# A change to a kernel

A Trainium2 kernel in raw Bass. Each change is traced through the code before it is run; then its result is given, and at the end why.

## The inputs

From the reference program:

~~~python
D_MODEL = 1024
BATCH = 1
SEQ = 1024
DEPTH = 1
DEC_BATCH = 1
DEC_SEQ = 256
PAST_LEN = 128
N_META = 16
HEAD_DIM = 64
N_HEADS = 8
N_KV_HEADS = 2
Q_PER_KV = N_HEADS // N_KV_HEADS
ATTN_W = N_HEADS * HEAD_DIM
KV_W = N_KV_HEADS * HEAD_DIM
REC_W = D_MODEL // 2
REC_BLOCKS = 8
REC_BW = REC_W // REC_BLOCKS
MIX_W = ATTN_W + REC_W
IN_COLS = ATTN_W + 2 * KV_W + 2 * REC_W
CONV_W = 4
CONV_LEFT = 2
RG_C = 8.0
WINDOW = 128
ATTN_BLK = 128
ROT_DIM = HEAD_DIM // 4
ROPE_THETA = 500000.0
N_GROUPS = 4
EXP_PER_GROUP = 8
N_EXPERTS = N_GROUPS * EXP_PER_GROUP
TOP_K = 2
D_EXPERT = D_MODEL // 2
MOE_BLK = 256
EPS = 1e-6
kernel_name = 'hymba_rglru_swa_hier_moe_encoder'
~~~

The reference program's inputs, by name, type and shape:

~~~text
x_prompt: float32 [1, 1024, 1024]
x_sample: float32 [1, 256, 1024]
meta_tokens: float32 [16, 1024]
ln_mix_g: float32 [1, 1024]
w_in: float32 [1, 1024, 1792]
conv_w: float32 [1, 4, 512]
conv_b: float32 [1, 512]
w_rgate_fwd: float32 [1, 8, 64, 64]
b_rgate_fwd: float32 [1, 512]
w_igate_fwd: float32 [1, 8, 64, 64]
b_igate_fwd: float32 [1, 512]
lam_fwd: float32 [1, 512]
w_rgate_bwd: float32 [1, 8, 64, 64]
b_rgate_bwd: float32 [1, 512]
w_igate_bwd: float32 [1, 8, 64, 64]
b_igate_bwd: float32 [1, 512]
lam_bwd: float32 [1, 512]
attn_sink: float32 [1, 8]
g_attn_out: float32 [1, 512]
g_rec_out: float32 [1, 512]
w_out: float32 [1, 1024, 1024]
ln_ffn_g: float32 [1, 1024]
w_router_grp: float32 [1, 1024, 4]
b_router_grp: float32 [1, 4]
w_router_exp: float32 [1, 1024, 32]
b_router_exp: float32 [1, 32]
w_exp_gate: float32 [1, 32, 1024, 512]
w_exp_up: float32 [1, 32, 1024, 512]
w_exp_down: float32 [1, 32, 512, 1024]
ln_final_g: float32 [1024]
~~~

## The kernel

This version passes the check below. Parts that the changes do not touch are left out, as marked.

~~~python
from contextlib import ExitStack, contextmanager
import numpy as np
import concourse.bass as bass
from concourse import mybir
F32 = mybir.dt.float32
F32R = mybir.dt.float32r
I32 = mybir.dt.int32
U32 = mybir.dt.uint32
ALU = mybir.AluOpType
ACT = mybir.ActivationFunctionType
AX = mybir.AxisListType
P = 128
D = 1024
META = 16
SEQS = (1024, 256)
REAL = sum(SEQS)
NB = REAL // P
COLS = META + REAL
KD = D // P
HEADS = 8
HD = 64
ATTN = HEADS * HD
REC = 512
FT = REC // P
FTILES = 14
NCH = 3
CH = COLS // NCH
BANK = 512
EXP = 32
FE = 512
EPS = 1e-6
NEG = -1e30
RING = 2
WIN = 3 * P
KEYS = WIN + META
# ... lines 36 to 46 left out
ROWS = REAL + P
ROUT = 40
def done(t):
# ... lines 50 to 56 left out
        def sem(name):
            made.append(ctx.enter_context(nc.semaphore(name)))
            return made[-1]
# ... lines 60 to 65 left out
def encoder(nc, a, out):
    top = ExitStack()
    with top:
        def sem(name):
            return top.enter_context(nc.semaphore(name))
        def dram(name, shape, dt):
            return nc.dram_tensor(name, shape, dt, kind="Internal").ap()
        h2_dram = dram("h2_dram", [ROWS, D], F32)
# ... lines 74 to 78 left out
        def keep(name, shape, dt=F32):
            return top.enter_context(nc.sbuf_tensor(name, shape, dt))
# ... lines 81 to 84 left out
        with ExitStack() as mixer:
            at = {}
            def mk(name, shape, dt=F32):
                at[name] = -(-nc.sbuf_base // 32) * 32
                return mixer.enter_context(nc.sbuf_tensor(name, shape, dt))
# ... lines 90 to 102 left out
            ps = mixer.enter_context(nc.psum_tensor("ps", [P, 8, BANK], F32))
# ... lines 104 to 106 left out
            last = mix(nc, mixer, sem, block, at, ps, a, (k_pre, v_pre), q_pre, rec, rstd_rec, wo_hi, wo_lo, k_dram, v_tok, v_meta,
                       ident, eps_t, iota_e, counts, h2_dram, u_dram, list_dram)
            make_table, store_table = plan(nc, mixer, sem, block, planned, counts, table_dram)
            experts(nc, mixer, sem, block, at, ps, a, last, ident, eps_t, table, table_in, make_table, store_table, list_dram, u_dram, h2_dram, late_dram, out)
def project(nc, sem, a, feat, k_pre, v_pre, ident, eps_t, iota_e, list_dram, h2_dram, u_dram, late_dram):
    with ExitStack() as ctx:
        def sb(name, shape, dt=F32):
            return ctx.enter_context(nc.sbuf_tensor(name, shape, dt))
        XT = FT
        xr = sb("xr", [P, FT, XRW])
        h_hi = sb("h_hi", [P, KD, COLS], F32R)
        h_lo = sb("h_lo", [P, KD, COLS], F32R)
# ... lines 119 to 136 left out
        ssq = [sb(f"ssq{s}", [P, 1]) for s in range(RING)]
        rms = [sb(f"rms{s}", [P, 1]) for s in range(RING)]
        rstd = [sb(f"rstd{s}", [P, 1]) for s in range(RING)]
        ps = ctx.enter_context(nc.psum_tensor("pj", [P, 8, BANK], F32))
# ... lines 141 to 156 left out
        x_turned = sem("x_turned")
# ... lines 158 to 182 left out
        def rows(t):
# ... lines 184 to 193 left out
        def _(sp):
            sp.dma_start(ident[:, :], a["ident"]).then_inc(consts_in, 16)
            sp.dma_start(g_bc, a["ln_mix_g"][0].partition_broadcast(P)).then_inc(consts_in, 16)
            def load_x(t, s):
                sp.wait_ge(xn_done, free(t))
                src = a["meta"] if isinstance(t, int) and t == 0 else a["x"][bass.ds(t * P - P, P), :]
                sp.dma_start(x_in[s][0:rows(t), :], src).then_inc(x_arrived[s], 16)
# ... lines 201 to 207 left out
            sp.dma_start(h2_dram[REAL:ROWS, :], zeros).then_inc(fill_dma, 16)
# ... lines 209 to 228 left out
        def _(pool):
# ... lines 230 to 233 left out
            pool.iota(spare, pattern=[[0, 2 * LINE]], base=REAL, channel_multiplier=1).then_inc(fills, 1)
        @block.scalar
        def _(act):
# ... lines 237 to 242 left out
            def norm(t, s, round_):
                n = rows(t)
                act.wait_ge(x_arrived[s], 16 * (round_ + 1))
                act.wait_ge(x_turned, free(t))
                act.activation(xn[s][0:n, :], x_in[s][0:n, :], ACT.Square, accum_out=ssq[s][0:n, :]).then_inc(squared, 1)
                act.wait_ge(squared, t + 1)
                act.activation(rms[s][0:n, :], ssq[s][0:n, :], ACT.Sqrt, bias=eps_t[0:n, :], scale=1.0 / D).then_inc(rms_done, 1)
            def hi(t, s):
                n = rows(t)
                act.wait_ge(x_turned, done(t))
                act.activation(h_hi[:, :, bass.ds(col(t), n)],
                               tr[s].rearrange("p b (k c) -> p (b k) c", c=P)[:, :, 0:n], ACT.Copy).then_inc(h_hi_done, 1)
            def split_w(f, s, round_):
# ... lines 256 to 260 left out
                act.activation(w_hi[s][:, :, :], w_raw[s][:, :, :], ACT.Copy).then_inc(w_hi_done, 1)
            def evacuate(f, s, c, put):
                act.wait_ge(proj_done, NCH * f + c + 1 + 2 * NCH)
                put(ps[:, (NCH * s + c) % 2, :], c).then_inc(proj_out, 1)
# ... lines 265 to 296 left out
            for c in range(NCH):
                for f in range(2):
                    n = 2 * c + f
                    act.wait_ge(proj_done, n + 1 + 2 * NCH)
                    put_xr(f)(ps[:, FIRST_BANKS[c][f], :], c).then_inc(proj_out, 1)
# ... lines 302 to 345 left out
        def _(dve):
# ... lines 347 to 355 left out
            def norm(t, s):
                n = rows(t)
                dve.wait_ge(rms_done, t + 1)
                dve.reciprocal(rstd[s][0:n, :], rms[s][0:n, :]).then_inc(rstd_done, 1)
                dve.wait_ge(rstd_done, t + 1)
                dve.scalar_tensor_tensor(out=xn[s][0:n, :], in0=x_in[s][0:n, :], scalar=rstd[s][0:n, :],
                                         in1=g_bc[0:n, :], op0=ALU.mult, op1=ALU.mult).then_inc(xn_done, 1)
            def lo(t, s):
                n = rows(t)
                dve.wait_ge(h_hi_done, done(t))
                dst = bass.ds(col(t), n)
                dve.tensor_tensor(h_lo[:, :, dst], tr[s].rearrange("p b (k c) -> p (b k) c", c=P)[:, :, 0:n],
                                  h_hi[:, :, dst].bitcast(F32), ALU.subtract).then_inc(h_lo_done, 1)
            def split_w(f, s):
                dve.wait_ge(w_hi_done, done(f))
                dve.tensor_tensor(w_lo[s][:, :, :], w_raw[s][:, :, :], w_hi[s][:, :, :].bitcast(F32),
                                  ALU.subtract).then_inc(w_lo_done, 1)
# ... lines 373 to 422 left out
            dve.wait_ge(conv_done, FT + 1)
# ... lines 424 to 454 left out
        def _(pe):
            pe.sem_inc(x_turned, RING)
# ... lines 457 to 459 left out
            def turn(t, s):
                n = rows(t)
                pe.wait_ge(xn_done, done(t))
                pe.wait_ge(h_lo_done, free(t))
                for k in range(KD):
                    mm = pe.transpose(tr[s][:, k // 4, (k % 4) * P:(k % 4) * P + n], xn[s][0:n, k * P:(k + 1) * P],
                                      ident[0:n, 0:n])
                mm.then_inc(x_turned, 1)
            def third(s, c, bank, ks=range(KD)):
                cols = slice(c * CH, (c + 1) * CH)
                for k in ks:
                    for n, (w, h) in enumerate(((w_hi, h_hi), (w_hi, h_lo), (w_lo, h_hi))):
                        mm = pe.matmul(ps[:, bank, 0:CH], w[s][:, k, :], h[:, k, cols],
                                       start=(k == 0 and n == 0), stop=(k == KD - 1 and n == 2))
                if ks[-1] == KD - 1:
                    mm.then_inc(proj_done, 1)
            def tile(f, s):
                pe.wait_ge(w_lo_done, done(f))
# ... lines 478 to 480 left out
            def gate_products(k, d):
                pe.wait_ge(gates_in, 16 * k + 16)
                pe.wait_ge(conv_done, k + 2)
                for bank, g, read in ((ps_r, 2 * d, r_done), (ps_i, 2 * d + 1, i_done)):
                    pe.wait_ge(read, 2 * k + d + 1)
                    for c in range(3):
                        n = min(BANK, RW - c * BANK)
                        mm = pe.matmul(bank[:, c, 0:n], gates[:, g, :], one(xr, k, c * BANK, c * BANK + n),
                                       start=True, stop=True)
                    mm.then_inc(gates_done, 1)
# ... lines 491 to 493 left out
            for c in range(NCH):
                for f in range(2):
                    for ks in (range(0, KD // 2), range(KD // 2, KD)):
# ... lines 497 to 499 left out
                        pe.wait_ge(h_lo_done, done(LAST_ROWS[c]))
                        pe.wait_ge(w_lo_done, done(f))
# ... lines 502 to 511 left out
def keys(nc, sem, a, k_pre, v_pre, yg, k_dram, v_tok, v_meta, wo_hi, wo_lo, rstd_rec, ident, eps_t):
    with ExitStack() as ctx:
        def sb(name, shape, dt=F32):
            return ctx.enter_context(nc.sbuf_tensor(name, shape, dt))
# ... lines 516 to 520 left out
        k_hi = sb("k_hi", [P, META + P + REAL + P], F32R)
        k_lo = sb("k_lo", [P, META + P + REAL + P], F32R)
        k_sin = sin
        v_small = sb("v_small", [META, P])
        square = sb("square", [P, FT, REAL])
        g_out = sb("g_out", [P, KD])
        wo_raw = sb("wo_raw", [P, KD, D])
        rms_r = sb("rms_r", [P, NB])
        ssq_r = sb("ssq_r", [P, NB])
        ps_k = ctx.enter_context(nc.psum_tensor("ps_k", [P, 3, BANK], F32))
        ps_v = ctx.enter_context(nc.psum_tensor("ps_v", [P, 3, BANK], F32))
        ps_s = ctx.enter_context(nc.psum_tensor("ps_s", [P, BANK], F32))
        ps_m = ctx.enter_context(nc.psum_tensor("ps_m", [P, BANK], F32))
# ... lines 534 to 554 left out
        columns = ((slice(0, META), slice(0, META)), (slice(META + P, META + P + REAL), slice(META, COLS)))
        block = ctx.enter_context(nc.Block())
        @block.sync
        def _(sp):
# ... lines 559 to 571 left out
            for part, (k, done) in enumerate(((k_hi, k_hi_done), (k_lo, k_lo_done))):
                sp.wait_ge(done, 1)
                for g in range(2):
                    for rows in (slice(0, HD), slice(HD, P)):
                        sp.dma_start(k_dram[rows, g, part, :].bitcast(F32), k[g * HD:(g + 1) * HD, :].bitcast(F32)).then_inc(k_stored, 16)
# ... lines 577 to 579 left out
        def _(pool):
            pool.memset(v_meta[:, :], 0.0).then_inc(cleared, 1)
            pool.memset(ones[:, :], 1.0).then_inc(cleared, 1)
            for t in (k_hi, k_lo):
                for lo in (META, META + P + REAL):
# ... lines 585 to 590 left out
        def _(pe):
            pe.transpose(ps_m[0:META, 0:P], v_pre[:, 0:META], ident[:, :]).then_inc(v_turned, 1)
            for b in range(NB):
                mm = pe.transpose(ps_v[:, b // 4, (b % 4) * P:(b % 4 + 1) * P],
                                  v_pre[:, META + b * P:META + (b + 1) * P], ident[:, :])
            mm.then_inc(v_turned, 1)
            pe.wait_ge(swap_in, 16)
            for c in range(NCH):
                mm = pe.matmul(ps_k[:, c, 0:CH], swap[:, :], k_pre[:, c * CH:(c + 1) * CH], start=True, stop=True)
            mm.then_inc(k_swapped, 1)
            pe.wait_ge(cleared, 4)
            for ft in range(FT):
                pe.wait_ge(sq_done, ft + 1)
                for b in range(NB):
                    n = ft * NB + b
                    mm = pe.matmul(ps_s[:, n:n + 1], square[:, ft, b * P:(b + 1) * P], ones[:, :], start=True, stop=True)
            mm.then_inc(ss_done, 1)
        @block.scalar
        def _(act):
            act.wait_ge(v_turned, 1)
            act.activation(v_small[:, :], ps_m[0:META, 0:P], ACT.Copy).then_inc(v_out, 1)
            act.wait_ge(v_turned, 2)
            act.activation(v_tok[:, P:(NB + 1) * P], ps_v[:, :, :].rearrange("p b c -> p (b c)")[:, 0:REAL], ACT.Copy)
            for ft in range(FT):
                act.activation(square[:, ft, :], yg[:, ft, META:COLS], ACT.Square).then_inc(sq_done, 1)
            act.wait_ge(k_summed, 1)
            for dst, src in columns:
                ins = act.activation(k_hi[:, dst], k_cos[:, src], ACT.Copy)
            ins.then_inc(k_hi_done, 1)
            act.wait_ge(g_out_in, 16)
            for k in range(KD):
                act.wait_ge(wo_in[k], 16)
                act.activation(wo_hi[:, k, :], wo_raw[:, k, :], ACT.Copy, scale=g_out[:, k:k + 1]).then_inc(wo_hi_done, 1)
# ... lines 624 to 626 left out
        def _(dve):
# ... lines 628 to 636 left out
            for dst, src in columns:
                ins = dve.tensor_tensor(k_lo[:, dst], k_cos[:, src], k_hi[:, dst].bitcast(F32), ALU.subtract)
            ins.then_inc(k_lo_done, 1)
            for k in range(KD):
                if k == KD // 2:
                    dve.wait_ge(ss_done, 1)
                    dve.tensor_reduce(ssq_r[:, :], ps_s[:, 0:FT * NB].rearrange("p (f b) -> p b f", b=NB), AX.X,
                                      ALU.add).then_inc(ss_summed, 1)
                dve.wait_ge(wo_hi_done, k + 1)
                dve.scalar_tensor_tensor(out=wo_lo[:, k, :], in0=wo_raw[:, k, :], scalar=g_out[:, k:k + 1],
                                         in1=wo_hi[:, k, :].bitcast(F32), op0=ALU.mult, op1=ALU.subtract)
# ... lines 648 to 650 left out
def mix(nc, ctx, sem, block, at, ps, a, spare, q_pre, rec, rstd_rec, w_hi, w_lo, k_dram, v_tok, v_meta, ident, eps_t, iota_e,
        counts, h2_dram, u_dram, list_dram):
    def sb(name, shape, dt=F32):
        at[name] = -(-nc.sbuf_base // 32) * 32
        return ctx.enter_context(nc.sbuf_tensor(name, shape, dt))
# ... lines 656 to 667 left out
    a_hi = sb("a_hi", [P, FT, P], F32R)
    a_lo = sb("a_lo", [P, FT, P], F32R)
    r_hi = sb("rec_hi", [P, FT, P], F32R)
    r_lo = sb("rec_lo", [P, FT, P], F32R)
    xh = [sb(f"xh{s}", [P, D]) for s in range(RING)]
    g_ffn = sb("g_ffn", [P, D])
# ... lines 674 to 677 left out
    before = sb("before_sb", [P, P])
# ... lines 679 to 681 left out
    u = spare[0][:, 0:D]
# ... lines 683 to 697 left out
    u_t = spare[1][:, 0:D].rearrange("p (k c) -> p k c", c=P)
# ... lines 699 to 722 left out
    ps_sc = [ps[:, s, :] for s in range(2)]
    ps_t = [ps[:, 2 + s, :] for s in range(2)]
    ps_y = [ps[:, 4 + s, :] for s in range(2)]
    ps_o = ps[:, 6, :]
    ps_x = ps[:, 7, :]
    waited = sem("m_waited")
# ... lines 729 to 789 left out
    CHUNK = 4 * FE
    places = dict(w_gate=at["feat"] + FT * COLS * 4, w_up=at["k_win00"], w_down=at["k_win00"] + 2 * CHUNK * 4)
# ... lines 792 to 794 left out
    def take_waits(eng):
        eng.sem_inc(waited, 1)
    def run(eng, step, peeled=2):
# ... lines 798 to 809 left out
    group_rows = ((slice(0, HD), slice(0, 4)), (slice(HD, P), slice(4, 8)))
# ... lines 811 to 814 left out
    def half(i):
        return slice(i * BANK, (i + 1) * BANK)
    @block.sync
    def _(sp):
        def tables(t, s):
            sp.dma_start(mask[s][:, :], a["masks"][bass.ds(t, 1), :, :].rearrange("o p c -> (o p) c")).then_inc(tables_in[s], 16)
            sp.dma_start(cos[s][:, :], a["cos"][:, bass.ds(META + t * P, P)]).then_inc(tables_in[s], 16)
            sp.dma_start(sin[s][:, :], a["sin"][:, bass.ds(META + t * P, P)]).then_inc(tables_in[s], 16)
        def load_x(t, s):
            sp.dma_start(xh[s][:, :], a["x"][bass.ds(t * P, P), :]).then_inc(x_in[s], 16)
        def swap_q(t):
            for own, other in ROTATED:
                sp.dma_start(q_alt[own:own + TURN, :].rearrange("p (h c) -> p h c", c=P),
                             q_pre[other:other + TURN, :, bass.ds(META + t * P, P)]).then_inc(q_swapped, 16)
# ... lines 829 to 854 left out
        def outer(b, s):
            if isinstance(b, int) and b == NB - 1:
                sp.wait_ge(y_read, 4 * b + 6)
                sp.dma_start(h2_dram[b * P:b * P + P, :], xh[s][:, :]).then_inc(h2_out, 16)
                sp.wait_ge(u_done, b + 1)
            else:
                sp.wait_ge(u_done, b + 1)
                sp.dma_start(h2_dram[bass.ds(b * P, P), :], xh[s][:, :]).then_inc(h2_out, 16)
            sp.dma_start(u_dram[bass.ds(b * P, P), :], u[:, :]).then_inc(u_out, 16)
# ... lines 864 to 886 left out
    def _(pool):
        def keys(s, dst, src, done):
            for g in range(2):
                pool.dma_start(k_win[s][g][:, :, dst], k_dram[:, g, :, src]).then_inc(done, 16)
        def window(t, s):
# ... lines 892 to 894 left out
            keys(s, slice(0, WIN), bass.ds(META + t * P, WIN), keys_in[s])
# ... lines 896 to 902 left out
        def rope_cos(t, s):
            pool.wait_ge(tables_in[s], tables_of(t, s))
            pool.wait_ge(q_lo_done, t + 1)
            pool.tensor_tensor(q_cos[:, :].rearrange("p (h c) -> p h c", c=P), q_pre[:, :, bass.ds(META + t * P, P)],
                               cos[s][:, :].unsqueeze(1).to_broadcast([P, 4, P]), ALU.mult).then_inc(q_cos_done, 1)
        def attn(t, s):
# ... lines 909 to 916 left out
            pool.tensor_tensor(r_lo[:, :, :], rec[:, :, bass.ds(t * P, P)], r_hi[:, :, :].bitcast(F32),
                               ALU.subtract).then_inc(r_lo_done, 1)
        def place(b, s):
# ... lines 920 to 922 left out
            for j in range(2):
                pool.tensor_copy(entry[j][s][:, 0:1].bitcast(I32), token[:, bass.ds(b, 1)]).then_inc(token_done, 1)
# ... lines 925 to 927 left out
            for j in range(2):
                pool.indirect_dma_start(list_dram, bass.IndirectOffsetOnAxis(ap=addr[s][:, j:j + 1], axis=0),
# ... lines 930 to 937 left out
        for s in range(RING):
            keys(s, slice(WIN, KEYS), slice(0, META), k_meta_in[s])
        run(pool, step)
    @block.tensor
    def _(pe):
        pe.sem_inc(av_done, 1)
        pe.sem_inc(logits_done, 1)
        def scores(t, s, heads):
# ... lines 946 to 950 left out
            for h in heads:
                pe.wait_ge(scaled, HEADS * t + h + 1)
                for part in range(2):
                    mm = pe.matmul(ps_sc[h % 2][:, 0:KEYS], q_parts[:, h, :], k_win[s][h // 4][:, part, :],
                                   start=(part == 0), stop=(part == 1))
                mm.then_inc(scored, 1)
        def turn_probs(t, heads):
            for h in heads:
# ... lines 959 to 961 left out
                for j in range(3):
                    mm = pe.transpose(ps_t[h % 2][:, j * P:(j + 1) * P], probs[:, h, j * P:(j + 1) * P], ident[:, :])
                mm.then_inc(turned, 1)
# ... lines 965 to 968 left out
        def times_v(t):
            pe.wait_ge(meta_out, t + 1)
            pe.matmul(ps_o[:, :], meta_t[:, :], v_meta[:, :], start=True, stop=False, skip_group_check=True)
            for h in range(HEADS):
                pe.wait_ge(pt_out, HEADS * t + h + 3)
                for j in range(3):
                    last = h == HEADS - 1 and j == 2
                    mm = pe.matmul(ps_o[:, h * HD:(h + 1) * HD], probs_t[:, h, j * P:(j + 1) * P],
                                   v_tok[:, bass.ds(t * P + j * P + (h // 4) * HD, HD)], start=False, stop=last,
                                   skip_group_check=True)
            mm.then_inc(av_done, 1)
        def turn_u(b, i, s):
# ... lines 981 to 983 left out
            for k in range(4):
                mm = pe.transpose(ps_t[1 - i][:, k * P:(k + 1) * P], xh[s][:, (4 * i + k) * P:(4 * i + k + 1) * P], ident[:, :])
            mm.then_inc(u_turned, 1)
        def route(b):
# ... lines 988 to 991 left out
            for k in range(KD):
                if k % 4 == 0:
                    pe.wait_ge(u_t_out, 2 * b + 3 + k // 4)
                mm = pe.matmul(ps_x[:, 0:ROUT], u_t[:, k, :], router[:, k, :], start=(k == 0), stop=(k == KD - 1))
            mm.then_inc(logits_done, 1)
        def turn_attn(b):
            pe.wait_ge(ao_done, b + 2)
            for k in range(FT):
                mm = pe.transpose(ps_t[0][:, k * P:(k + 1) * P], attn_o[:, k * P:(k + 1) * P], ident[:, :])
            mm.then_inc(ao_turned, 1)
        def out_product(b, part, i, ks=range(FT)):
            x_hi, x_lo, k0 = ((r_hi, r_lo, FT), (a_hi, a_lo, 0))[part]
# ... lines 1004 to 1008 left out
            for k in ks:
                for n, (x, w) in enumerate(((x_hi, w_hi), (x_hi, w_lo), (x_lo, w_hi))):
                    mm = pe.matmul(ps_y[i][:, :], x[:, k, :], w[:, k0 + k, half(i)],
                                   start=(k == 0 and n == 0), stop=(k == FT - 1 and n == 2))
            if ks[-1] == FT - 1:
                mm.then_inc(y_done, 1)
# ... lines 1015 to 1063 left out
    def _(act):
# ... lines 1065 to 1071 left out
        def sink_and_rec(t):
# ... lines 1073 to 1077 left out
            act.activation(r_hi[:, :, :], rec[:, :, bass.ds(t * P, P)], ACT.Copy).then_inc(r_hi_done, 1)
        def probs_out(t, heads):
            for h in heads:
# ... lines 1081 to 1083 left out
                act.activation(probs_t[:, h, :], ps_t[h % 2][:, 0:WIN], ACT.Copy).then_inc(pt_out, 1)
        def meta_copy(t):
            act.wait_ge(meta_turned, t + 1)
            act.activation(meta_t[:, :], ps_o[:, 0:P], ACT.Copy).then_inc(meta_out, 1)
        def u_out_of_psum(b, i):
            act.wait_ge(logits_done, b + 1)
            act.wait_ge(u_turned, 2 * b + i + 1)
            act.activation(u_t[:, 4 * i:4 * i + 4, :], ps_t[1 - i][:, :].rearrange("p (k c) -> p k c", c=P), ACT.Copy
# ... lines 1092 to 1097 left out
        def q_split(t):
            act.wait_ge(q_summed, t + 1)
            act.wait_ge(scored, HEADS * t) if not isinstance(t, int) or t > 0 else None
            for rows, heads in group_rows:
                ins = act.activation(q_parts[rows, heads, :], q_cos[rows, :].rearrange("p (h c) -> p h c", c=P), ACT.Copy)
# ... lines 1103 to 1112 left out
        def attn_split(b):
            act.wait_ge(y_done, 4 * b) if not isinstance(b, int) or b > 0 else None
            act.wait_ge(ao_turned, b + 1)
            act.activation(a_hi[:, :, :], ps_t[0][:, :].rearrange("p (k c) -> p k c", c=P), ACT.Copy).then_inc(a_hi_done, 1)
        def h2_rms(b, s):
# ... lines 1118 to 1124 left out
            act.activation(rms_h[:, :], ssq_h[:, :], ACT.Sqrt, bias=eps_t[:, :], scale=1.0 / D).then_inc(rms_h_done, 1)
# ... lines 1126 to 1156 left out
    def _(dve):
# ... lines 1158 to 1172 left out
        def split_q(t):
            dve.wait_ge(q_hi_done, t + 1)
            for (own, heads), (other, _) in (group_rows, group_rows[::-1]):
                ins = dve.tensor_tensor(q_parts[other, heads, :], q_cos[own, :].rearrange("p (h c) -> p h c", c=P),
                                        q_parts[own, heads, :].bitcast(F32), ALU.subtract)
# ... lines 1178 to 1203 left out
        def route(b):
# ... lines 1205 to 1224 left out
            then(dve.tensor_tensor(ediff[:, :], etop[:, 1:2], etop[:, 0:1], ALU.subtract))
# ... lines 1226 to 1245 left out
        def attn_split(b):
            dve.wait_ge(a_hi_done, b + 1)
            dve.wait_ge(y_done, 4 * b) if not isinstance(b, int) or b > 0 else None
            dve.tensor_tensor(a_lo[:, :, :], ps_t[0][:, :].rearrange("p (k c) -> p k c", c=P), a_hi[:, :, :].bitcast(F32),
                              ALU.subtract).then_inc(a_lo_done, 1)
# ... lines 1251 to 1254 left out
        def residual(b, s, part, i):
# ... lines 1256 to 1260 left out
            factor = rstd_rec[:, bass.ds(b, 1)] if part == 0 else rstd_a[:, 0:1]
            dve.wait_ge(y_done, 4 * b + 2 * part + i + 1)
            dve.scalar_tensor_tensor(out=xh[s][:, half(i)], in0=ps_y[i][:, :], scalar=factor, in1=xh[s][:, half(i)],
# ... lines 1264 to 1344 left out
            if t is not None and has_next(t):
                split_q(t + 1)
        rope_q(0, 0)
        split_q(0)
        dve.wait_ge(sink_in, 16)
        dve.wait_ge(cleared, 4)
        run(dve, step)
# ... lines 1352 to 1358 stand in the diff
    ones = sb("p_ones", [P, EXP])
    n_col = sb("n_col", [P, 1])
    table = sb("table", [1, MAXBLK * FIELDS], I32)
    set_up = sem("p_set_up")
    table_in = sem("p_table_in")
    @block.gpsimd
    def _(pool):
# ... lines 1366 to 1369 left out
def plan(nc, ctx, sem, block, planned, counts, table_dram):
    ones, n_col, set_up, table, table_in = planned
    def sb(name, shape, dt=F32):
        return ctx.enter_context(nc.sbuf_tensor(name, shape, dt))
# ... lines 1374 to 1386 left out
    def make_table(dve):
# ... lines 1388 to 1402 left out
        then(dve.tensor_tensor(offset[:, :], n_col[:, :], n_blocks[:, :], ALU.subtract))
# ... lines 1404 to 1419 left out
def experts(nc, ctx, sem, block, at, ps, a, last, ident, eps_t, table, table_in, make_table, store_table, list_dram, u_dram, h2_dram, late_dram, out):
    KG, KDN = 4, 2
    CHUNK = KG * FE
    raws, raw_in, mixed = last
    def sb(name, shape, dt=F32):
        return ctx.enter_context(nc.sbuf_tensor(name, shape, dt))
    def over(name, shape, offset, dt=F32):
# ... lines 1427 to 1429 left out
    yg_at, q_at, window_at = at["feat"], at["feat"] + FT * COLS * 4, at["k_win00"]
    raw_g, raw_u, raw_d = (raws[w] for w in ("w_gate", "w_up", "w_down"))
    g_hi, g_lo = chunks("g_hi", at["wo_hi"]), chunks("g_lo", at["wo_hi"] + 2 * CHUNK * 4)
    u_hi, u_lo = chunks("u_hi", at["wo_lo"]), chunks("u_lo", at["wo_lo"] + 2 * CHUNK * 4)
    d_hi, d_lo = chunks("d_hi", window_at + 4 * CHUNK * 4), chunks("d_lo", yg_at)
    z_late = over("z_late", [P, D], window_at + 6 * CHUNK * 4)[:, :]
    x = over("ex", [P, D], yg_at + 2 * CHUNK * 4)
    lists = over("lists", [P, LINE, 2], q_at + 2 * CHUNK * 4, I32)
    x_hi = over("ex_hi", [P, KD, P], at["g_ffn"], F32R)
    x_lo = over("ex_lo", [P, KD, P], at["v_pre"], F32R)
    y = over("y_sb", [P, D], at["k_pre"])
    silu = over("silu", [P, FE], at["a_hi"])
    hid = over("hid", [P, FE], at["a_lo"])
# ... lines 1443 to 1462 stand in the diff
    g_arrived, u_arrived, d_arrived = (raw_in[w] for w in ("w_gate", "w_up", "w_down"))
    g_hi_done, u_hi_done, d_hi_done = sem("e_g_hi_done"), sem("e_u_hi_done"), sem("e_d_hi_done")
    g_lo_done, u_lo_done, d_lo_done = sem("e_g_lo_done"), sem("e_u_lo_done"), sem("e_d_lo_done")
    g_used, u_used, d_used = sem("e_g_used"), sem("e_u_used"), sem("e_d_used")
    lists_in = sem("e_lists_in")
    first_listed = sem("e_first_listed")
    x0_turned = sem("e_x0_turned")
# ... lines 1470 to 1473 left out
    y_listed = sem("e_y_listed")
    x_in = sem("e_x_in")
    x_turned = sem("e_x_turned")
    x_hi_done = sem("e_x_hi_done")
    x_lo_done = sem("e_x_lo_done")
    silu_done = sem("e_silu_done")
    hid_done = sem("e_hid_done")
    hid_turned = sem("e_hid_turned")
    h_hi_done = sem("e_h_hi_done")
    h_lo_done = sem("e_h_lo_done")
# ... lines 1484 to 1490 stand in the diff
    normed = sem("c_normed")
    stored = sem("c_stored")
# ... lines 1493 to 1503 stand in the diff
    ups = (raw_u, u_hi, u_lo, u_arrived, u_hi_done, u_lo_done, u_used)
    downs = (raw_d, d_hi, d_lo, d_arrived, d_hi_done, d_lo_done, d_used)
    def field(eng, n, c, top):
        at = FIELDS * n + c
        where = slice(at, at + 1) if isinstance(n, int) else bass.ds(at, 1)
        return eng.value_load(table[0:1, where], min_val=0, max_val=top)
    def is_new(eng, m):
# ... lines 1511 to 1514 left out
    def _(sp):
        def load(weights, k, e, c, kind):
            raw, arrived = kind[0], kind[3]
            src = weights[bass.ds(e, 1), :, :].rearrange("o (c p k) f -> c p (o k f)", p=P, k=k)[c]
            sp.dma_start(raw[c][:, :], src).then_inc(arrived[c], 16)
        def load_new(m, weights, k, kind):
            e, new = field(sp, m, 0, EXP - 1), is_new(sp, m)
            lo_done, arrived = kind[5], kind[3]
            for c in range(2):
                sp.wait_ge(lo_done, 2 * m - 1 + c)
                sp.sem_inc(waited_sp, 1)
# ... lines 1526 to 1538 left out
        sp.sem_inc(waited_sp, 1)
        load_new(1, a["w_gate"], KG, gates)
        load_new(1, a["w_up"], KG, ups)
        load_new(2, a["w_gate"], KG, gates)
        load_new(2, a["w_up"], KG, ups)
        load_new(1, a["w_down"], KDN, downs)
        sp.dma_start(g_final[:, :], a["ln_final_g"][0].partition_broadcast(P)).then_inc(g_in, 16)
        most = blocks_less_2(sp)
        with sp.Fori(0, most - 1) as i:
# ... lines 1548 to 1566 stand in the diff
        sp.wait_ge(stored, 16 * NB)
    @block.gpsimd
    def _(pool):
        def copy_list(m, dst, done):
            if isinstance(m, int) and m == 0:
                pool.tensor_copy(dst[:, :], lists[:, 0, :]).then_inc(done, 1)
                return
            col = field(pool, m, 1, LINE - BLKS)
            pool.tensor_copy(dst[:, :], lists[:, bass.ds(col, 1), :].rearrange("p o c -> p (o c)")).then_inc(done, 1)
        def gather(m):
            if isinstance(m, int) and m == 0:
                pool.wait_ge(first_listed, 16)
            else:
                pool.wait_ge(x_in, 16 * m)
                pool.wait_ge(x_turned, m)
                pool.sem_inc(waited, 1)
                copy_list(m, ix_x, x_listed)
                pool.wait_ge(x_listed, m)
            pool.sem_inc(waited, 1)
            pool.indirect_dma_start(x[:, :], None, u_dram, bass.IndirectOffsetOnAxis(ap=ix_x[:, 0:1], axis=0),
                                    bounds_check=REAL - 1, oob_is_err=False).then_inc(x_in, 16)
        def list_y(m):
            if not isinstance(m, int) or m > 0:
                pool.wait_ge(y_added, 16 * m)
                pool.sem_inc(waited, 1)
            copy_list(m, ix_y, y_listed)
        def add_to_h2(m):
            pool.wait_ge(y_out, m + 2)
            pool.sem_inc(waited, 1)
            pool.indirect_dma_start(h2_dram, bass.IndirectOffsetOnAxis(ap=ix_y[:, 0:1], axis=0), y[:, :], None,
                                    compute_op=ALU.add).then_inc(y_added, 16)
# ... lines 1598 to 1604 left out
        list_y(0)
        pool.wait_ge(table_in, 16)
        for m in range(1, 3):
            gather(m)
        most = blocks_less_2(pool)
        with pool.Fori(0, most - 1) as i:
            gather(i + 3)
            add_to_h2(i)
            list_y(i + 1)
        copy_list(most, ix_a, tail_listed)
        copy_list(most + 1, ix_b, tail_listed)
        add_to_h2(most - 1)
# ... lines 1617 to 1623 stand in the diff
        pool.indirect_dma_start(late_dram, bass.IndirectOffsetOnAxis(ap=ix_a[:, 0:1], axis=0), y[:, :], None).then_inc(late_out, 16)
# ... lines 1625 to 1640 stand in the diff
        pe.sem_inc(y_out, 1)
        pe.sem_inc(h_lo_done, 1)
        def turn_x(m):
            pe.wait_ge(x_in, 16 * m + 16)
            if not isinstance(m, int) or m > 0:
                pe.wait_ge(x_lo_done, m)
            for c in range(2):
                for k in range(KG):
                    mm = pe.transpose(ps_x[:, c, k * P:(k + 1) * P], x[:, c * FE + k:(c + 1) * FE:KG], ident[:, :])
                if c == 0 and isinstance(m, int) and m == 0:
                    mm.then_inc(x0_turned, 1)
            mm.then_inc(x_turned, 1)
        def product(ps, n, kind):
            hi, lo, lo_done, used = kind[1], kind[2], kind[5], kind[6]
            for c in range(2):
# ... lines 1656 to 1658 left out
                for k in range(KG):
                    for j, (xs, w) in enumerate(((x_hi, hi), (x_hi, lo), (x_lo, hi))):
                        mm = pe.matmul(ps[:, :], xs[:, c * KG + k, :], w[c][:, k * FE:(k + 1) * FE],
                                       start=(c == 0 and k == 0 and j == 0), stop=(c == 1 and k == KG - 1 and j == 2))
                mm.then_inc(used, 1)
# ... lines 1664 to 1669 left out
            if not isinstance(n, int) or n > 0:
                pe.wait_ge(hid_done, n)
            product(ps_u, n, ups)
        def turn_hid(m):
            pe.wait_ge(hid_done, m + 1)
            pe.wait_ge(h_lo_done, m + 1)
            for c in range(2):
                for k in range(KDN):
# ... lines 1678 to 1694 stand in the diff
        gate(0)
        up(0)
        turn_x(1)
        pe.wait_ge(table_in, 16)
        most = blocks_less_2(pe)
        with pe.Fori(0, most) as i:
            gate(i + 1)
# ... lines 1702 to 1714 stand in the diff
            raw, hi, arrived, hi_done, used = kind[0], kind[1], kind[3], kind[4], kind[6]
            for c in range(2):
                act.wait_ge(arrived[c], 16 * m + 16)
                if not isinstance(m, int) or m > 0:
                    act.wait_ge(used, 2 * m - 1 + c)
                act.activation(hi[c][:, :], raw[c][:, :], ACT.Copy).then_inc(hi_done, 1)
        def split_new(m, kind):
            arrived, hi_done = kind[3], kind[4]
# ... lines 1723 to 1730 left out
        def x_split(m):
            act.wait_ge(x_turned, m + 1)
            act.activation(x_hi[:, :, :], ps_x[:, :, :].rearrange("p b (k c) -> p (b k) c", c=P), ACT.Copy).then_inc(x_hi_done, 1)
# ... lines 1734 to 1738 left out
        def hid_split(m):
            act.wait_ge(hid_turned, m + 1)
            act.activation(h_hi[:, :, :], ps_h[:, :].rearrange("p (k c) -> p k c", c=P), ACT.Copy).then_inc(h_hi_done, 1)
        def y_from_psum(m, ix):
            act.wait_ge(d_used, 2 * m + 2)
            if ix is ix_y:
                act.wait_ge(y_listed, m + 1)
            else:
                act.wait_ge(tail_listed, 2)
                act.wait_ge(y_added, 16 * m)
            act.activation(y[:, :], ps_y[:, :, :].rearrange("p b c -> p (b c)"), ACT.Copy,
                           scale=ix[:, 1:2].bitcast(F32)).then_inc(y_out, 1)
# ... lines 1751 to 1755 left out
        act.activation(x_hi[:, 0:KG, :], ps_x[:, 0, :].rearrange("p (k c) -> p k c", c=P), ACT.Copy).then_inc(x0_hi_done, 1)
        act.wait_ge(x_turned, 1)
        act.activation(x_hi[:, KG:KD, :], ps_x[:, 1, :].rearrange("p (k c) -> p k c", c=P), ACT.Copy).then_inc(x_hi_done, 1)
# ... lines 1759 to 1764 left out
        most = blocks_less_2(act)
        with act.Fori(0, most) as i:
            silu_of(i + 1)
            hid_split(i)
# ... lines 1769 to 1771 left out
            y_from_psum(i, ix_y)
            split_new(i + 1, downs)
        def root(b):
            act.wait_ge(squared, b + 1)
            act.activation(rms[:, b:b + 1], ssq[:, b:b + 1], ACT.Sqrt, bias=eps_t[:, :], scale=1.0 / D).then_inc(rms_done, 1)
        def square_of(b, rows):
            act.wait_ge(squared, b) if b else None
# ... lines 1779 to 1802 stand in the diff
            raw, hi, lo, hi_done, lo_done = kind[0], kind[1], kind[2], kind[4], kind[5]
            for c in range(2):
                dve.wait_ge(hi_done, 2 * m + c + 1)
                dve.tensor_tensor(lo[c][:, :], raw[c][:, :], hi[c][:, :].bitcast(F32), ALU.subtract).then_inc(lo_done, 1)
        def split_new(m, kind):
            hi_done, lo_done = kind[4], kind[5]
            new = is_new(dve, m)
# ... lines 1810 to 1816 left out
        def x_split(m):
            dve.wait_ge(x_hi_done, m + 1)
            dve.tensor_tensor(x_lo[:, :, :], ps_x[:, :, :].rearrange("p b (k c) -> p (b k) c", c=P),
                              x_hi[:, :, :].bitcast(F32), ALU.subtract).then_inc(x_lo_done, 1)
        def hidden(n):
            dve.wait_ge(u_used, 2 * n + 2)
            dve.wait_ge(silu_done, n + 1)
            if not isinstance(n, int) or n > 0:
                dve.wait_ge(hid_turned, n)
            dve.tensor_tensor(hid[:, :], ps_u[:, :], silu[:, :], ALU.mult).then_inc(hid_done, 1)
        def hid_split(m):
            dve.wait_ge(h_hi_done, m + 1)
            dve.tensor_tensor(h_lo[:, :, :], ps_h[:, :].rearrange("p (k c) -> p k c", c=P), h_hi[:, :, :].bitcast(F32),
                              ALU.subtract).then_inc(h_lo_done, 1)
# ... lines 1831 to 1833 left out
        dve.tensor_tensor(x_lo[:, 0:KG, :], ps_x[:, 0, :].rearrange("p (k c) -> p k c", c=P), x_hi[:, 0:KG, :].bitcast(F32),
                          ALU.subtract).then_inc(x0_lo_done, 1)
        dve.wait_ge(x_hi_done, 1)
        dve.tensor_tensor(x_lo[:, KG:KD, :], ps_x[:, 1, :].rearrange("p (k c) -> p k c", c=P), x_hi[:, KG:KD, :].bitcast(F32),
                          ALU.subtract).then_inc(x_lo_done, 1)
# ... lines 1839 to 1842 left out
        hidden(0)
        x_split(1)
        split_new(1, ups)
        most = blocks_less_2(dve)
        with dve.Fori(0, most) as i:
            hid_split(i)
            split_new(i + 2, gates)
            hidden(i + 1)
# ... lines 1851 to 1853 left out
        def last_down(c):
            dve.wait_ge(l_hi_done, c + 1)
            dve.tensor_tensor(g_lo[c][:, :], raw_d[c][:, :], g_hi[c][:, :].bitcast(F32), ALU.subtract).then_inc(l_lo_done, 1)
        def norm(b, rows):
            dve.wait_ge(rms_done, b + 1)
            dve.reciprocal(rstd[:, b:b + 1], rms[:, b:b + 1]).then_inc(rstd_done, 1)
            dve.wait_ge(rstd_done, b + 1)
# ... lines 1861 to 1890 stand in the diff
        w = w.reshape(KD, P, -1)
        q = [np.r_[h * HD:(h + 1) * HD, (h + 4) * HD:(h + 5) * HD] for h in range(4)]
        k, v, *rec = (np.arange(c, c + P) for c in range(ATTN, w.shape[2], P))
        cols = [*rec, *q, k, v]
        return np.stack([w[:, :, c].transpose(1, 0, 2) for c in cols])
    def per_feature(v):
        return v.reshape(FT, P).T
    gates = np.zeros((FT, P, 4, P), f)
    for g, name in enumerate(("w_rgate_fwd", "w_igate_fwd", "w_rgate_bwd", "w_igate_bwd")):
        for ft in range(FT):
# ... lines 1901 to 1904 left out
    router = np.zeros((D, ROUT), f)
# ... lines 1906 to 1923 left out
    last = (SEQS[0] // P - 1, NB - 1)
# ... lines 1925 to 1928 left out
    before = (np.arange(P)[:, None] < np.arange(P)[None, :]).astype(f)
    return {
# ... lines 1931 to 1935 left out
        "vecs": np.stack([per_feature(v) for v in vecs], axis=2),
        "sink": i["attn_sink"],
        "g_out": np.stack([i["g_attn_out"][0].reshape(FT, P), i["g_rec_out"][0].reshape(FT, P)]).reshape(KD, P).T.copy(),
        "w_out": i["w_out"][0].reshape(KD, P, D).transpose(1, 0, 2),
# ... lines 1940 to 1954 left out
def kernel(**inputs):
# ... lines 1956 to 1961 left out
    out = nc.dram_tensor("out", (REAL, D), F32, kind="ExternalOutput").ap()
    encoder(nc, a, out)
    got = run(nc, [{f"in_{n}": v for n, v in arrays.items()}], core_ids=[0]).results[0]["out"]
    return got[0:SEQS[0]][None], got[SEQS[0]:REAL][None]
~~~

## The check

Each version is built for the chip and then run in the instruction-level simulator with its race detector on. The run must end, and the outputs must be finite and agree with the reference within bounds. A version can fail by a data race, a semaphore race, a deadlock, NaN or inf, wrong values, a read of memory that it has not written, or a refusal by the build. The simulator fills memory that was never written with NaN and refuses most reads of bytes that still belong to an earlier tile.

## Change 1, to the kernel above

~~~diff
--- before.py
+++ after.py
@@ -1352,7 +1352,6 @@
     return raws, raw_in, dict(y_done=y_done, y_read=y_read, u_out=u_out, u_done=u_done, h2_out=h2_out, listed=listed, r_lo_done=r_lo_done,
                               logits_done=logits_done, u_t_out=u_t_out)
 PLAN_STEPS = 17
-EARLY = 4
 def plan_tensors(nc, ctx, sem, block):
     def sb(name, shape, dt=F32):
         return ctx.enter_context(nc.sbuf_tensor(name, shape, dt))
@@ -1443,20 +1442,24 @@
     h_hi = over("hid_hi", [P, FT, P], at["rec_hi"], F32R)
     h_lo = over("hid_lo", [P, FT, P], at["rec_lo"], F32R)
     g_final = over("g_final", [P, D], at["attn_o"])
-    z = [t[:, i * D:(i + 1) * D] for t in (*raw_g, *raw_u) for i in range(2)]
+    z = [t[:, i * D:(i + 1) * D] for t in raw_g for i in range(2)]
     z += [over(f"cz{s}", [P, D], at[f"xh{s}"])[:, :] for s in range(2)]
+    z += [t[:, i * D:(i + 1) * D] for t in raw_u for i in range(2)]
+    z_c = x[:, :]
+    l_hi, l_lo = x_hi[:, 0:FT, :], x_lo[:, 0:FT, :]
     z_a = over("z_a", [P, D], at["v_tok"])[:, :]
     z_b = over("z_b", [P, D], at["v_tok"] + D * 4)[:, :]
     ix_x = sb("ix_x", [P, 2], I32)
     ix_y = sb("ix_y", [P, 2], I32)
     ix_a = sb("ix_a", [P, 2], I32)
     ix_b = sb("ix_b", [P, 2], I32)
-    ssq = sb("c_ssq", [P, NB + 2])
-    rms = sb("c_rms", [P, NB + 2])
-    rstd = sb("c_rstd", [P, NB + 2])
+    ssq = sb("c_ssq", [P, NB + 3])
+    rms = sb("c_rms", [P, NB + 3])
+    rstd = sb("c_rstd", [P, NB + 3])
     ps_g, ps_u = ps[:, 0, :], ps[:, 1, :]
     ps_x, ps_y = ps[:, 2:4, :], ps[:, 4:6, :]
     ps_h = ps[:, 6, :]
+    ps_l = ps[:, 0:2, :]
     square = ps_x.rearrange("p b c -> p (b c)")
     waited = sem("e_waited")
     waited_sp = sem("e_waited_sp")
@@ -1484,7 +1487,7 @@
     y_out = sem("e_y_out")
     y_added = sem("e_y_added")
     g_in = sem("c_g_in")
-    z_in = [sem(f"c_z_in{b}") for b in range(NB)]
+    z_in = [sem(f"c_z_in{b}") for b in range(NB // 2)]
     squared = sem("c_squared")
     rms_done = sem("c_rms_done")
     rstd_done = sem("c_rstd_done")
@@ -1493,11 +1496,13 @@
     tail_listed = sem("e_tail_listed")
     a_in = sem("c_a_in")
     b_in = sem("c_b_in")
+    c_in = sem("c_c_in")
+    lh_hi_done = sem("e_lh_hi_done")
+    lh_lo_done = sem("e_lh_lo_done")
     summed = sem("c_summed")
     late_out = sem("c_late_out")
     late_in = sem("c_late_in")
-    a_stored = sem("c_a_stored")
-    b_stored = sem("c_b_stored")
+    late_stored = sem("c_late_stored")
     l_hi_done = sem("e_l_hi_done")
     l_lo_done = sem("e_l_lo_done")
     gates = (raw_g, g_hi, g_lo, g_arrived, g_hi_done, g_lo_done, g_used)
@@ -1548,19 +1553,21 @@
             load_new(i + 3, a["w_gate"], KG, gates)
             load_new(i + 3, a["w_up"], KG, ups)
             load_new(i + 2, a["w_down"], KDN, downs)
+        sp.wait_ge(g_lo_done, 2 * most + 4)
+        sp.sem_inc(waited_sp, 1)
+        sp.wait_ge(y_added, 16 * (most - 1))
+        sp.sem_inc(waited_sp, 1)
+        for b in range(6):
+            sp.dma_start(z[b], h2_dram[b * P:(b + 1) * P, :]).then_inc(z_in[b // 2], 16)
+        sp.wait_ge(u_lo_done, 2 * most + 4)
+        sp.sem_inc(waited_sp, 1)
+        for b in range(6, NB):
+            sp.dma_start(z[b], h2_dram[b * P:(b + 1) * P, :]).then_inc(z_in[b // 2], 16)
         last = field(sp, most + 1, 0, EXP - 1)
         for c in range(2):
             sp.wait_ge(d_lo_done, 2 * most + 1 + c)
             sp.sem_inc(waited_sp, 1)
             load(a["w_down"], KDN, last, c, downs)
-        sp.wait_ge(g_lo_done, 2 * most + 4)
-        sp.sem_inc(waited_sp, 1)
-        sp.wait_ge(u_lo_done, 2 * most + 4)
-        sp.sem_inc(waited_sp, 1)
-        sp.wait_ge(y_added, 16 * most)
-        sp.sem_inc(waited_sp, 1)
-        for b in range(NB):
-            sp.dma_start(z[b], h2_dram[b * P:(b + 1) * P, :]).then_inc(z_in[b], 16)
         for b in range(NB):
             sp.wait_ge(normed, b + 1)
             sp.dma_start(out[b * P:(b + 1) * P, :], z[b]).then_inc(stored, 16)
@@ -1617,7 +1624,9 @@
         pool.wait_ge(tail_listed, 2)
         pool.wait_ge(y_added, 16 * most)
         pool.sem_inc(waited, 1)
-        for ix, rows, done in ((ix_a, z_a, a_in), (ix_b, z_b, b_in)):
+        pool.wait_ge(x_turned, most + 2)
+        pool.sem_inc(waited, 1)
+        for ix, rows, done in ((ix_a, z_a, a_in), (ix_b, z_b, b_in), (ix_y, z_c, c_in)):
             pool.indirect_dma_start(rows, None, h2_dram, bass.IndirectOffsetOnAxis(ap=ix[:, 0:1], axis=0)).then_inc(done, 16)
         pool.wait_ge(y_out, most + 2)
         pool.sem_inc(waited, 1)
@@ -1625,16 +1634,12 @@
         pool.wait_ge(late_out, 16)
         pool.indirect_dma_start(z_late, None, late_dram, bass.IndirectOffsetOnAxis(ap=ix_b[:, 0:1], axis=0)).then_inc(late_in, 16)
         pool.wait_ge(stored, 16 * NB)
-        pool.wait_ge(normed, NB + 1)
-        pool.sem_inc(waited, 1)
-        pool.indirect_dma_start(out, bass.IndirectOffsetOnAxis(ap=ix_a[:, 0:1], axis=0), z_a, None,
-                                bounds_check=REAL - 1, oob_is_err=False).then_inc(a_stored, 16)
-        pool.wait_ge(a_stored, 16)
-        pool.wait_ge(normed, NB + 2)
-        pool.sem_inc(waited, 1)
-        pool.indirect_dma_start(out, bass.IndirectOffsetOnAxis(ap=ix_b[:, 0:1], axis=0), z_b, None,
-                                bounds_check=REAL - 1, oob_is_err=False).then_inc(b_stored, 16)
-        pool.wait_ge(b_stored, 16)
+        for i, (ix, rows) in enumerate(((ix_y, z_c), (ix_a, z_a), (ix_b, z_b))):
+            pool.wait_ge(normed, NB + 1 + i)
+            pool.sem_inc(waited, 1)
+            pool.indirect_dma_start(out, bass.IndirectOffsetOnAxis(ap=ix[:, 0:1], axis=0), rows, None,
+                                    bounds_check=REAL - 1, oob_is_err=False).then_inc(late_stored, 16)
+            pool.wait_ge(late_stored, 16 * i + 16)
         pool.sem_inc(waited, 1)
     @block.tensor
     def _(pe):
@@ -1678,17 +1683,28 @@
                     mm = pe.transpose(ps_h[:, (c * KDN + k) * P:(c * KDN + k + 1) * P],
                                       hid[:, c * 2 * P + k:(c + 1) * 2 * P:KDN], ident[:, :])
             mm.then_inc(hid_turned, 1)
-        def down(m, ready, need, his, los):
+        def down_half(c, ps_out, hs, ls, his, los):
+            for k in range(KDN):
+                for i in range(2):
+                    cols = slice(k * D + i * BANK, k * D + (i + 1) * BANK)
+                    for j, (h, w) in enumerate(((hs, his), (hs, los), (ls, his))):
+                        mm = pe.matmul(ps_out[:, i, :], h[:, c * KDN + k, :], w[c][:, cols],
+                                       start=(c == 0 and k == 0 and j == 0), stop=(c == 1 and k == KDN - 1 and j == 2))
+            return mm
+        def down(m, his, los, between=None):
             pe.wait_ge(h_lo_done, m + 2)
             pe.wait_ge(y_out, m + 1)
             for c in range(2):
-                pe.wait_ge(ready, need + c)
-                for k in range(KDN):
-                    for i in range(2):
-                        cols = slice(k * D + i * BANK, k * D + (i + 1) * BANK)
-                        for j, (h, w) in enumerate(((h_hi, his), (h_hi, los), (h_lo, his))):
-                            mm = pe.matmul(ps_y[:, i, :], h[:, c * KDN + k, :], w[c][:, cols],
-                                           start=(c == 0 and k == 0 and j == 0), stop=(c == 1 and k == KDN - 1 and j == 2))
+                if c == 1 and between is not None:
+                    turn_hid(between)
+                pe.wait_ge(d_lo_done, 2 * m + 1 + c)
+                mm = down_half(c, ps_y, h_hi, h_lo, his, los)
+                mm.then_inc(d_used, 1)
+        def last_down():
+            pe.wait_ge(lh_lo_done, 1)
+            for c in range(2):
+                pe.wait_ge(l_lo_done, c + 1)
+                mm = down_half(c, ps_l, l_hi, l_lo, g_hi, g_lo)
                 mm.then_inc(d_used, 1)
         pe.wait_ge(mixed["u_t_out"], 2 * NB + 2)
         turn_x(0)
@@ -1702,13 +1718,12 @@
             turn_hid(i)
             up(i + 1)
             turn_x(i + 2)
-            down(i, d_lo_done, 2 * i + 1, d_hi, d_lo)
+            down(i, d_hi, d_lo)
         gate(most + 1)
         turn_hid(most)
-        down(most, d_lo_done, 2 * most + 1, d_hi, d_lo)
         up(most + 1)
-        turn_hid(most + 1)
-        down(most + 1, l_lo_done, 1, g_hi, g_lo)
+        down(most, d_hi, d_lo, between=most + 1)
+        last_down()
     @block.scalar
     def _(act):
         def split(m, kind):
@@ -1779,24 +1794,32 @@
             act.activation(square[:, :], rows, ACT.Square, accum_out=ssq[:, b:b + 1]).then_inc(squared, 1)
             root(b)
         def square_z(b):
-            act.wait_ge(z_in[b], 16)
+            act.wait_ge(z_in[b // 2], 32)
             square_of(b, z[b])
+        hid_split(most)
+        for b in range(2):
+            square_z(b)
         silu_of(most + 1)
-        hid_split(most)
         for c in range(2):
             act.wait_ge(d_arrived[c], 16 * most + 32)
             act.wait_ge(g_used, 2 * most + 4)
             act.activation(g_hi[c][:, :], raw_d[c][:, :], ACT.Copy).then_inc(l_hi_done, 1)
+        for b in range(2, 6):
+            square_z(b)
+        act.wait_ge(hid_turned, most + 2)
+        act.wait_ge(u_used, 2 * most + 4)
+        act.activation(l_hi, ps_h[:, :].rearrange("p (k c) -> p k c", c=P), ACT.Copy).then_inc(lh_hi_done, 1)
+        for b in range(6, 8):
+            square_z(b)
         y_from_psum(most, ix_a)
-        for b in range(EARLY):
+        for b in range(8, NB):
             square_z(b)
-        hid_split(most + 1)
-        for b in range(EARLY, NB):
-            square_z(b)
+        act.wait_ge(c_in, 16)
+        square_of(NB, z_c)
         act.wait_ge(summed, 1)
-        square_of(NB, z_a)
+        square_of(NB + 1, z_a)
         act.wait_ge(summed, 3)
-        square_of(NB + 1, z_b)
+        square_of(NB + 2, z_b)
     @block.vector
     def _(dve):
         def split(m, kind):
@@ -1861,30 +1884,33 @@
             dve.scalar_tensor_tensor(out=rows, in0=rows, scalar=rstd[:, b:b + 1], in1=g_final[:, :],
                                      op0=ALU.mult, op1=ALU.mult).then_inc(normed, 1)
         hid_split(most)
+        dve.wait_ge(g_in, 16)
+        for b in range(2):
+            norm(b, z[b])
         last_down(0)
         last_down(1)
-        dve.wait_ge(g_in, 16)
-        for b in range(EARLY // 2):
+        hidden(most + 1)
+        for b in range(2, 5):
             norm(b, z[b])
-        hidden(most + 1)
-        for b in range(EARLY // 2, EARLY):
+        dve.wait_ge(lh_hi_done, 1)
+        dve.tensor_tensor(l_lo, ps_h[:, :].rearrange("p (k c) -> p k c", c=P), l_hi.bitcast(F32), ALU.subtract).then_inc(lh_lo_done, 1)
+        for b in range(5, 8):
             norm(b, z[b])
         dve.wait_ge(a_in, 16)
         dve.wait_ge(y_out, most + 2)
         dve.tensor_tensor(z_a, z_a, y[:, :], ALU.add).then_inc(summed, 1)
-        hid_split(most + 1)
-        for b in range(EARLY, NB - 1):
+        for b in range(8, NB):
             norm(b, z[b])
+        norm(NB, z_c)
+        norm(NB + 1, z_a)
         dve.wait_ge(late_in, 16)
         dve.wait_ge(b_in, 16)
         dve.tensor_tensor(z_b, z_b, z_late, ALU.add).then_inc(summed, 1)
         dve.wait_ge(summed, 2)
         dve.wait_ge(d_used, 2 * most + 4)
-        dve.scalar_tensor_tensor(out=z_b, in0=ps_y[:, :, :].rearrange("p b c -> p (b c)"), scalar=ix_b[:, 1:2].bitcast(F32),
+        dve.scalar_tensor_tensor(out=z_b, in0=ps_l.rearrange("p b c -> p (b c)"), scalar=ix_b[:, 1:2].bitcast(F32),
                                  in1=z_b, op0=ALU.mult, op1=ALU.add).then_inc(summed, 1)
-        norm(NB - 1, z[NB - 1])
-        norm(NB, z_a)
-        norm(NB + 1, z_b)
+        norm(NB + 2, z_b)
 def layouts(i):
     f = np.float32
     def feature_tiles(w):
~~~

### Trace

1. Hunks in order.
- `EARLY` is removed.
- `z` is reordered: raw_g halves are z[0..3], `cz0/cz1` are z[4..5], raw_u halves are z[6..9].
- `z_c` is `x`. `l_hi`/`l_lo` are the first FT slices of `x_hi`/`x_lo`. The statistics tiles grow to NB+3 columns. `ps_l` is banks 0 and 1.
- `z_in` becomes five semaphores, two DMAs each. New semaphores are `c_in`, `lh_hi_done`, `lh_lo_done` and `late_stored`.
- SP: z loads move before the last `w_down` load, and the `y_added` wait drops from `16 * most` to `16 * (most - 1)`.
- Pool: a third gather (`ix_y` into `z_c`) and three ordered output scatters.
- PE: `down_half`, `down(..., between=)`, and `last_down` into `ps_l`.
- ACT and DVE: tail order changed, with norms NB, NB+1 and NB+2.

2. Shapes and indices. raw_g[c] has 2048 columns, so two chunks give four 1024-column z tiles. 4 + 2 + 4 = 10 = NB. The last norm uses column NB+2 = 12 of 13. The three small tiles grow 12 bytes in total. `l_hi` is [P, 4, P], matching `ps_h` with four k slices, and `h[:, c * KDN + k, :]` reaches index 3. These fit.

3. `z_in[b // 2]`: two loads give 32, and ACT waits for 32. The Trainium skill's DMA page says intermediate counts do not identify landed bytes; here 32 is the full sum of both loads, so both tiles have landed.

4. Can `square_z(0)` overwrite `ps_x` (banks 2, 3) while DVE still reads it in `x_split(most + 1)`? ACT first runs `hid_split(most)`, waiting for `hid_turned >= most + 1`. PE issues `turn_hid(most)` after `gate(most + 1)`, whose products read `x_hi` and `x_lo`. The gate's wait lines are left out, but that product needs the finished `x_lo`. With the wait that use implies, the read is over. No later `turn_x` exists.

5. Is `x_hi` free when `l_hi` is written? ACT waits `u_used >= 2 * most + 4`, which is the second chunk of `up(most + 1)`, and the gate product is ahead of it on PE. Matmuls complete in program order per the Trainium skill's TensorE page. DVE writes `l_lo` after `lh_hi_done`, hence after the same point. Both overlays are closed.

6. Banks 0 and 1 in `last_down`. PE waits `lh_lo_done`. That follows `lh_hi_done`, which waits `hid_turned >= most + 2`, which needs `hid_done` from `hidden(most + 1)`. That op read bank 1 and waited for `silu_done`, the reader of bank 0. Both readers are done. The final DVE read waits `d_used >= 2 * most + 4`, exactly the last increment.

7. `down(most, between=most + 1)`. Chunk 0 runs, then transposes go to bank 6, then chunk 1 accumulates in banks 4 and 5. The transposes touch a different bank, so no has_written bit of the sum is cleared. `turn_hid(most + 1)` waits `h_lo_done >= most + 2`: one seed plus most + 1 splits, met by `hid_split(most)`, after which bank 6 is free. `h_hi`/`h_lo` keep block `most`, since the last split goes elsewhere.

8. Deadlock around the tail. DVE `norm(0)`, `norm(1)` need ACT squares 0 and 1, which need SP's first loads, which need `g_lo_done` from the DVE loop and `most - 1` adds. DVE then needs `l_hi_done`. ACT needs `silu_of(most + 1)`, from `gate(most + 1)`, and the last `w_down`, which SP loads after `u_lo_done` and `d_lo_done` from the loop. `hidden(most + 1)` needs `up(most + 1)`, which stands before `down` on PE. PE's `turn_hid` then proceeds, ACT writes `l_hi`, and DVE writes `l_lo`. ACT squares 6 and 7, then `y_from_psum(most)` with `d_used 2 * most + 2`. DVE's norms 5..7 need only squares before that. No cycle.

9. `z_c` on `x`: Pool waits `x_turned >= most + 2`, the last `turn_x`, before the gather. It also waits `y_added >= 16 * most`. `ix_y` still holds list `most - 1`, set by the loop's final `list_y(most - 1)`. ACT waits `c_in`; DVE follows through `rms_done`. Closed.

10. Values for tokens shared among blocks. Scatter order is c, a, b. c holds h2 after `most` adds. a adds its y. b adds `z_late` and its own product. A token in two blocks is finally written by the later one, and `late_stored` waits order the three scatters. Every row of block `most - 1` is overwritten in `out` after `stored >= 16 * NB`. Stale z rows therefore do not survive.

11. Now the lowered wait. SP runs `sp.wait_ge(y_added, 16 * (most - 1))` and then `sp.dma_start(z[b], h2_dram[b * P:(b + 1) * P, :])`. Pool's loop issues adds 0 to most - 2. After it, `add_to_h2(most - 1)` issues an indirect DMA into `h2_dram` with `compute_op=ALU.add`. Take most = 20: SP needs 304, add 19 raises the count from 304 to 320. Does another wait order add 19 against the loads?

12. SP's other waits are `g_lo_done >= 44` and, for b >= 6, `u_lo_done >= 44`. Both come from weight splitting in DVE's loop at i = 19, independent of the completion of add 19. In the other direction, Pool's add waits only `y_out >= 21`, with no wait on `z_in`. `hid_split` and `x_turned` do not pass through this DMA's completion either. The old wait for 16 * most is gone, and the 16 * most waits on Pool and in `y_from_psum` do not reach SP.

13. So the reads of all 1280 real rows by the ten z loads and the read-modify-write of the listed rows of block most - 1 are unordered. A nonempty expert block names real tokens, so bytes overlap. The later scatter repairs the values, yet the accesses themselves remain concurrent. The Trainium skill's DMA page orders DMAs only through completion semaphores.

14. Forecast: values and progress appear sound, while the unordered `h2_dram` pair is a data race that exists on every schedule as a missing order. The remaining uncertainty is whether the detector records the rows of an indirect DRAM accumulation. The expected first failure is this data race.

Verdict before the run: it fails with a data race (chance of passing: 40 in 100).

### Result

The version failed with a data race.

~~~text
RaceCondition: Single-core race (core 0)
WRITE(h2_dram) without proper synchronization with prior op READ(h2_dram) that updates c_z_in0 to 16, but this WRITE only waited on c_z_in0 >= 0 since its last clear or decrement (12 increments before that are not counted). Both are SDMA packets (numbered per (queue, engine) ring, over the whole run, in the order their producers registered them): prior is packets on HWDGE queue of SP (qSPDynamicHW) engines 0,1,2,3,4,5,6,7,8,9,10,11,12,13,14,15 (#374 on engine 0); current is packet #111 on SWDGE queue 0 (qPoolDynamic) engine 0: different DMA queues, and nothing but a waited semaphore orders pac [cut]
Prior Instruction I-5909 :  SP DMACopy out=[dt.float32@raw_w_gate0_1907_set:[[2048, 128], [1, 1024]]] in=[dt.float32@h2_dram_set:[[1024, 128], [1, 1024]]] queue=qSPDynamicHW mode=Copy oob_is_err=True cce_op=AluOpType.bypass single_packet=False ant_dge_precooked=True  update:S[c_z_in0]+=16
Current Instruction I-6185 :  PL DMACopy out=[dt.float32@h2_dram_set:[[1024, 1408], [1, 1024]]] in=[dt.float32@y_sb_5402_set:[[1024, 128], [1, 1024]], dt.int32@ix_y_set:[[2, 128], [1, 1]], R[Pool_last_index_6183]] queue=qPoolDynamic mode=Copy oob_is_err=True cce_op=AluOpType.add single_packet=False ant_dge_precooked=False  update:S[e_y_added]+=16
~~~

## Trying a fix

Steps 11 to 13 found it: I-6185, the last `y_added` accumulation, writes `h2_dram` having waited only `c_z_in0 >= 0`, against I-5909, SP's first z load. Pool can wait for all five full `z_in` counts before `add_to_h2(most - 1)`; raising SP's wait would undo the early loads.

~~~diff
--- before.py
+++ after.py
@@ -1621,4 +1621,6 @@
         copy_list(most, ix_a, tail_listed)
         copy_list(most + 1, ix_b, tail_listed)
+        for arrived in z_in:
+            pool.wait_ge(arrived, 32)
         add_to_h2(most - 1)
         pool.wait_ge(tail_listed, 2)
~~~

Each `z_in` receives 16 from two loads, so 32 on all five orders every z read before the last add. SP's loads need only the first `most - 1` adds and the loop's weight splits, so no cycle is expected. Stale rows of block `most - 1` are replaced through `z_c`. The remaining risk is a second fault hidden by this one, in the bank, `x` or `x_hi` overlays; the traced waits make that the smaller likelihood. Chance of passing: 82 in 100.

The patched version ran through, but was refused by a rule of the check.

~~~text
negative_wait: it waits on a semaphore against a negative constant, or a register that may be negative, for which a chip waits for ever: leave such a wait out: ['SP_tmp_5905']
~~~

### A second try, on top of the first

The first fault is gone: no race is reported after the `z_in` waits, and the run ended. Another one that it hid now shows. The new message names `SP_tmp_5905`, a register on SP whose value may be negative in a wait. Its number stands just before I-5909, SP's first z load, and the wait printed there is `sp.wait_ge(y_added, 16 * (most - 1))`, which change 1 brought in. The amount is lowered by subtraction, which is likely why the check takes it as one that may be negative. The former `16 * most` was not. A repair has to supply the order after add `most - 2` without subtraction. Pool's `list_y(m)` waits for `y_added >= 16 * m` and then raises `y_listed` to m + 1, so `y_listed >= most` stands for that same point.

~~~diff
--- before.py
+++ after.py
@@ -1556,5 +1556,5 @@
         sp.wait_ge(g_lo_done, 2 * most + 4)
         sp.sem_inc(waited_sp, 1)
-        sp.wait_ge(y_added, 16 * (most - 1))
+        sp.wait_ge(y_listed, most)
         sp.sem_inc(waited_sp, 1)
         for b in range(6):
~~~

`list_y(0)` and the `most - 1` loop calls raise `y_listed` to exactly `most`, the last one after `y_added` has reached `16 * (most - 1)`. SP's loads thus stay behind the same adds, and Pool still issues the last add behind the loads. `list_y(most - 1)` needs nothing from those loads, so no cycle arises. The risk is a bound on `most` that is itself negative, yet `16 * most` passed in the version before. Chance of passing: 90 in 100.

The patched version passed the check.

The last run passed, on the simulator and not on a chip. It confirms that both patches together suffice; the `y_listed` hunk was not run without the `z_in` waits. The patch cures the race with a real order: the last add can name any rows, and the five counts together cover every z read. It gives up the overlap of that add with the z loads. Which lower bound `most` has is not shown here, since `blocks_less_2` is left out. The second hunk stands for the same point in Pool's order. With 1280 tokens, `TOP_K` 2 and at most 128 rows in a block there are at least 20 blocks, so if `most` is that number less 2, the refused amount was at least 16 * 17 = 272. On that reading the hunk only satisfies the rule on what the register may hold, and the `z_in` waits are what cures the race.

## Why change 1 failed

The z loads and the add run on different DMA queues, and only a waited completion semaphore orders them. Before the change SP waited `y_added` for `16 * most`, so the loads followed the last add. The change let the loads start one add earlier, and `add_to_h2(most - 1)` waited for none of them.

The second fault has its own rule: a wait amount must not be negative, nor come from a register that may be, since a chip waits for ever on it. Subtracting inside `16 * (most - 1)` broke that rule. In Pool's loop `list_y(i + 1)` waits for that same count in its last round, with an index that starts at 1, and is not refused; `y_listed` passes the order on.

By the code a chip's output would survive the race (not run). The overlapping real rows are those in `ix_y`. They are gathered again after `y_added` reaches `16 * most` and scattered over `out` after `stored` reaches `16 * NB`. A plain read does not disturb the add, so for the race the checker alone objects.

The trace in hindsight. The forecast was right. Steps 11 to 13 decided it and hold. The numbers for most = 20 recount correctly: 16 * 19 = 304, then 320; 2 * 20 + 4 = 44; `y_out` 19 + 2 = 21. Step 4 rested on the left-out wait lines of the gate, and step 12 on the left-out split of `ups` in DVE's loop. The result settles the doubt in step 14: the detector does record the indirect accumulate into `h2_dram`. The trace named no second fault, though step 11 quotes the wait that the first try's run was refused for: it asked which adds the amount covers, and not whether it may be negative. The patched version passed, which bears out the progress argued in step 8.

To carry over. When a change lowers the semaphore count that bulk DRAM loads wait for, find each DMA that writes that tensor and is no longer counted, and check that it is ordered after the loads, which on another queue or engine takes a wait for their completion, even where its rows are rewritten in the output afterwards. Check also for a wait whose register amount is lowered by subtraction: the check refuses a register that may be negative, so where another semaphore stands for the same point, wait on that one without subtraction.
